# Third output-projection tile moved to the mean-statistics PSUM banks, and the final layer norm's second half brought forward on DVE, ACT and Pool

A Trainium2 kernel in raw Bass, reviewed for correctness before it was run.

## The reference

~~~python
import math
import jax, jax.numpy as jnp
from jax import lax
import numpy as np
D_MODEL = 1024
BATCH = 1
SEQ = 128
DEPTH = 2
DEC_BATCH = 1
DEC_SEQ = 512
PAST_LEN = 128
GRID_W = 64
N_MIXERS = 2
N_DA = (DEPTH + 1) // 2
N_ML = DEPTH // 2
DA_HEADS = 8
DA_DK = 64
DA_DV = 2 * DA_DK
DA_QK = DA_HEADS * 2 * DA_DK
DA_V = DA_HEADS * DA_DV
ML_HEADS = 4
ML_DK = D_MODEL // 2 // ML_HEADS
ML_DV = D_MODEL // ML_HEADS
ML_QK = ML_HEADS * ML_DK
ML_V = ML_HEADS * ML_DV
ML_GATES = 2 * 2 * ML_HEADS
ML_IN = 2 * ML_QK + 2 * ML_V + ML_GATES
ML_CHUNK = 64
CONV_W = 3
D_FF = 2816
Q_BLOCK = 128
ROPE_THETA = 10000.0
ALPHA = (2 * DEPTH) ** 0.25
BETA = (8 * DEPTH) ** -0.25
EPS = 1e-5
kernel_name = 'hybrid_diffattn_mlstm_dit_step'
def layer_norm(x, g, b):
    xf = x.astype(jnp.float32)
    mu = jnp.mean(xf, axis=-1, keepdims=True)
    var = jnp.mean(jnp.square(xf - mu), axis=-1, keepdims=True)
    return ((xf - mu) * lax.rsqrt(var + EPS) * g + b).astype(x.dtype)
def post_norm(x, y, g, b):
    return layer_norm(ALPHA * x + y, g, b)
def modulate(x, shift, scale):
    return x * (1 + scale) + shift
def dwconv3(x, w, b):
    L = x.shape[1]
    xp = jnp.pad(x, ((0, 0), (1, 1), (0, 0)))
    return xp[:, :L] * w[0] + xp[:, 1:L + 1] * w[1] + xp[:, 2:] * w[2] + b
def conv_ffn(h, w_up, conv_w, conv_b, w_down):
    u = dwconv3(h @ w_up, conv_w, conv_b)
    g, val = jnp.split(u, 2, axis=-1)
    return (jax.nn.silu(g) * val) @ w_down
def rope_2d(x):
    L = x.shape[1]
    rows = L // GRID_W
    row = jnp.repeat(jnp.arange(rows), GRID_W).astype(jnp.float32)
    col = jnp.tile(jnp.arange(GRID_W), rows).astype(jnp.float32)
    half = DA_DK // 2
    nf = half // 2
    inv = ROPE_THETA ** (-jnp.arange(nf, dtype=jnp.float32) / nf)
    def rot(xa, pos):
        ang = pos[:, None] * inv[None, :]
        cos = jnp.cos(ang)[None, :, None, None, :]
        sin = jnp.sin(ang)[None, :, None, None, :]
        x1, x2 = xa[..., :nf], xa[..., nf:]
        return jnp.concatenate([x1 * cos - x2 * sin, x2 * cos + x1 * sin], axis=-1)
    xf = x.astype(jnp.float32)
    return jnp.concatenate([rot(xf[..., :half], row), rot(xf[..., half:], col)], axis=-1).astype(x.dtype)
def da_project(h, w_qkv):
    B, L, _ = h.shape
    q, k, v = jnp.split(h @ w_qkv, [DA_QK, 2 * DA_QK], axis=-1)
    return (q.reshape(B, L, DA_HEADS, 2, DA_DK), k.reshape(B, L, DA_HEADS, 2, DA_DK),
            v.reshape(B, L, DA_HEADS, DA_DV))
def da_lambda(lam, layer):
    lam_init = 0.8 - 0.6 * math.exp(-0.3 * layer)
    lf = lam.astype(jnp.float32)
    lam_full = jnp.exp(jnp.sum(lf[0] * lf[1])) - jnp.exp(jnp.sum(lf[2] * lf[3])) + lam_init
    return lam_full, lam_init
def diff_attend(q, k, v, lam):
    B, Lq = q.shape[:2]
    nb = Lq // Q_BLOCK
    qb = jnp.moveaxis(q.reshape(B, nb, Q_BLOCK, DA_HEADS, 2, DA_DK), 1, 0)
    scale = DA_DK ** -0.5
    def block(qi):
        s = jnp.einsum('bqhmd,bkhmd->bhmqk', qi, k).astype(jnp.float32) * scale
        p = jax.nn.softmax(s, axis=-1)
        a = (p[:, :, 0] - lam * p[:, :, 1]).astype(v.dtype)
        return jnp.einsum('bhqk,bkhd->bqhd', a, v)
    o = lax.map(block, qb)
    return jnp.moveaxis(o, 0, 1).reshape(B, Lq, DA_HEADS, DA_DV)
def da_output(o, subln_w, lam_init, w_o):
    B, L = o.shape[:2]
    of = o.astype(jnp.float32)
    of = of * lax.rsqrt(jnp.mean(jnp.square(of), axis=-1, keepdims=True) + EPS) * subln_w
    of = of * (1.0 - lam_init)
    return of.astype(o.dtype).reshape(B, L, DA_V) @ w_o
def ml_project(h, w_in, conv_w, conv_b, b_gate):
    B, L, _ = h.shape
    qk, v, o, gates = jnp.split(h @ w_in, [2 * ML_QK, 2 * ML_QK + ML_V, 2 * ML_QK + 2 * ML_V], axis=-1)
    qk = jax.nn.silu(dwconv3(qk, conv_w, conv_b))
    q, k = jnp.split(qk, 2, axis=-1)
    q = q.reshape(B, L, ML_HEADS, ML_DK).transpose(0, 2, 1, 3)
    k = k.reshape(B, L, ML_HEADS, ML_DK).transpose(0, 2, 1, 3) * (ML_DK ** -0.5)
    v = v.reshape(B, L, ML_HEADS, ML_DV).transpose(0, 2, 1, 3)
    gates = (gates + b_gate).astype(jnp.float32).reshape(B, L, 2, 2, ML_HEADS)
    gates = jnp.transpose(gates, (2, 3, 0, 4, 1))
    ig = gates[:, 0]
    lf = jax.nn.log_sigmoid(gates[:, 1])
    return q, k, v, o, ig, lf
def mlstm_scan(q, k, v, ig, lf, C0, n0, m0):
    B, H, L, _ = q.shape
    nc = L // ML_CHUNK
    def chunks(x):
        x = x.astype(jnp.float32).reshape((B, H, nc, ML_CHUNK) + x.shape[3:])
        return jnp.moveaxis(x, 2, 0)
    tril = jnp.tril(jnp.ones((ML_CHUNK, ML_CHUNK), dtype=bool))
    def step(carry, inp):
        C, n, m = carry
        qc, kc, vc, ic, fc = inp
        b = jnp.cumsum(fc, axis=-1)
        intra = jnp.where(tril, b[..., :, None] - b[..., None, :] + ic[..., None, :], -jnp.inf)
        inter = b + m[..., None]
        m_row = jnp.maximum(inter, jnp.max(intra, axis=-1))
        w_intra = jnp.exp(intra - m_row[..., None])
        w_inter = jnp.exp(inter - m_row)
        s = jnp.einsum('bhtd,bhsd->bhts', qc, kc) * w_intra
        num = w_inter[..., None] * jnp.einsum('bhtd,bhde->bhte', qc, C) + jnp.einsum('bhts,bhse->bhte', s, vc)
        den = w_inter * jnp.einsum('bhtd,bhd->bht', qc, n) + jnp.sum(s, axis=-1)
        h = num / jnp.maximum(jnp.abs(den), jnp.exp(-m_row))[..., None]
        b_last = b[..., -1]
        dec = b_last[..., None] - b + ic
        m_new = jnp.maximum(b_last + m, jnp.max(dec, axis=-1))
        w_s = jnp.exp(dec - m_new[..., None])
        carry_w = jnp.exp(b_last + m - m_new)
        C_new = carry_w[..., None, None] * C + jnp.einsum('bhs,bhsd,bhse->bhde', w_s, kc, vc)
        n_new = carry_w[..., None] * n + jnp.einsum('bhs,bhsd->bhd', w_s, kc)
        return (C_new, n_new, m_new), h
    carry0 = (C0.astype(jnp.float32), n0.astype(jnp.float32), m0.astype(jnp.float32))
    (C, n, m), h = lax.scan(step, carry0, (chunks(q), chunks(k), chunks(v), chunks(ig), chunks(lf)))
    h = jnp.moveaxis(h, 0, 2).reshape(B, H, L, ML_DV)
    return h, C, n, m
def ml_bidir(q, k, v, ig, lf, C0, n0, m0):
    hf, Cf, nf, mf = mlstm_scan(q, k, v, ig[0], lf[0], C0[:, 0], n0[:, 0], m0[:, 0])
    rev = lambda x: jnp.flip(x, axis=2)
    hb, Cb, nb, mb = mlstm_scan(rev(q), rev(k), rev(v), rev(ig[1]), rev(lf[1]), C0[:, 1], n0[:, 1], m0[:, 1])
    h = hf + rev(hb)
    return h, jnp.stack([Cf, Cb], axis=1), jnp.stack([nf, nb], axis=1), jnp.stack([mf, mb], axis=1)
def ml_output(h, o, norm_w, w_out):
    B, H, L, _ = h.shape
    mu = jnp.mean(h, axis=-1, keepdims=True)
    var = jnp.mean(jnp.square(h - mu), axis=-1, keepdims=True)
    hn = (h - mu) * lax.rsqrt(var + EPS) * norm_w.astype(jnp.float32)[:, None, :]
    hn = hn.transpose(0, 2, 1, 3).reshape(B, L, ML_V).astype(o.dtype)
    return (jax.nn.sigmoid(o) * hn) @ w_out
def setup_inputs(seed: int = 0) -> dict:
    key = jax.random.key(seed)
    ks = jax.random.split(key, 32)
    nrm = lambda k, shape, s: jax.random.normal(k, shape, jnp.float32) * s
    ada_b = jnp.concatenate([nrm(ks[6], (DEPTH, 2, 2 * D_MODEL), 0.02),
                             1.0 + nrm(ks[7], (DEPTH, 2, D_MODEL), 0.02)], axis=-1).reshape(DEPTH, 6 * D_MODEL)
    ib = nrm(ks[16], (N_ML, 2, 1, ML_HEADS), 0.1)
    fb = jnp.linspace(3.0, 6.0, ML_HEADS, dtype=jnp.float32)[None, None, None, :] + nrm(ks[17], (N_ML, 2, 1, ML_HEADS), 0.1)
    ml_b_gate = jnp.concatenate([ib, fb], axis=2).reshape(N_ML, ML_GATES)
    return {
        'x_prompt': nrm(ks[0], (BATCH, SEQ, D_MODEL), 1.0),
        'x_sample': nrm(ks[1], (DEC_BATCH, DEC_SEQ, D_MODEL), 1.0),
        'c': nrm(ks[2], (DEC_BATCH, D_MODEL), 1.0),
        'cache_k': nrm(ks[3], (DEC_BATCH, N_DA, PAST_LEN, DA_HEADS, 2, DA_DK), 1.0),
        'cache_v': nrm(ks[4], (DEC_BATCH, N_DA, PAST_LEN, DA_HEADS, DA_DV), 1.0),
        'state_C': nrm(ks[24], (DEC_BATCH, N_ML, 2, ML_HEADS, ML_DK, ML_DV), 0.5),
        'state_n': nrm(ks[25], (DEC_BATCH, N_ML, 2, ML_HEADS, ML_DK), 0.5),
        'state_m': nrm(ks[26], (DEC_BATCH, N_ML, 2, ML_HEADS), 1.0),
        'c_ctx': nrm(ks[5], (D_MODEL,), 1.0),
        'ada_w': nrm(ks[8], (DEPTH, D_MODEL, 6 * D_MODEL), 0.02),
        'ada_b': ada_b,
        'ln_g': 1.0 + nrm(ks[9], (DEPTH, 2, D_MODEL), 0.02),
        'ln_b': nrm(ks[10], (DEPTH, 2, D_MODEL), 0.02),
        'da_w_qkv': nrm(ks[11], (N_DA, D_MODEL, 2 * DA_QK + DA_V), D_MODEL ** -0.5),
        'da_lam': nrm(ks[12], (N_DA, 4, DA_DK), 0.1),
        'da_subln': 1.0 + nrm(ks[13], (N_DA, DA_DV), 0.02),
        'da_w_o': nrm(ks[14], (N_DA, DA_V, D_MODEL), BETA * DA_V ** -0.5),
        'ml_w_in': nrm(ks[15], (N_ML, D_MODEL, ML_IN), D_MODEL ** -0.5),
        'ml_conv_w': nrm(ks[18], (N_ML, CONV_W, 2 * ML_QK), 0.5),
        'ml_conv_b': nrm(ks[19], (N_ML, 2 * ML_QK), 0.02),
        'ml_b_gate': ml_b_gate,
        'ml_norm_w': 1.0 + nrm(ks[20], (N_ML, ML_HEADS, ML_DV), 0.02),
        'ml_w_out': nrm(ks[21], (N_ML, ML_V, D_MODEL), BETA * ML_V ** -0.5),
        'ffn_w_up': nrm(ks[22], (DEPTH, D_MODEL, 2 * D_FF), D_MODEL ** -0.5),
        'ffn_conv_w': nrm(ks[23], (DEPTH, CONV_W, 2 * D_FF), 0.5),
        'ffn_conv_b': nrm(ks[27], (DEPTH, 2 * D_FF), 0.02),
        'ffn_w_down': nrm(ks[28], (DEPTH, D_FF, D_MODEL), BETA * D_FF ** -0.5),
    }
def reference(x_prompt, x_sample, c, cache_k, cache_v, state_C, state_n, state_m, c_ctx,
              ada_w, ada_b, ln_g, ln_b, da_w_qkv, da_lam, da_subln, da_w_o,
              ml_w_in, ml_conv_w, ml_conv_b, ml_b_gate, ml_norm_w, ml_w_out,
              ffn_w_up, ffn_conv_w, ffn_conv_b, ffn_w_down):
    cond_p = jax.nn.silu(c_ctx)
    cond_s = jax.nn.silu(c)
    xp, xs = x_prompt, x_sample
    bp = x_prompt.shape[0]
    new_k, new_v, new_C, new_n, new_m = [], [], [], [], []
    for i in range(DEPTH):
        j = i // N_MIXERS
        mod_p = jnp.split(cond_p @ ada_w[i] + ada_b[i], 6, axis=-1)
        mod_s = jnp.split((cond_s @ ada_w[i] + ada_b[i])[:, None, :], 6, axis=-1)
        hp = modulate(xp, mod_p[0], mod_p[1])
        hs = modulate(xs, mod_s[0], mod_s[1])
        if i % N_MIXERS == 0:
            lam, lam_init = da_lambda(da_lam[j], i)
            qp, kp, vp = da_project(hp, da_w_qkv[j])
            yp = da_output(diff_attend(qp, kp, vp, lam), da_subln[j], lam_init, da_w_o[j])
            new_k.append(kp)
            new_v.append(vp)
            qs, ks_, vs = da_project(hs, da_w_qkv[j])
            k_all = jnp.concatenate([cache_k[:, j], rope_2d(ks_)], axis=1)
            v_all = jnp.concatenate([cache_v[:, j], vs], axis=1)
            ys = da_output(diff_attend(rope_2d(qs), k_all, v_all, lam), da_subln[j], lam_init, da_w_o[j])
        else:
            qp, kp, vp, op, igp, lfp = ml_project(hp, ml_w_in[j], ml_conv_w[j], ml_conv_b[j], ml_b_gate[j])
            zC = jnp.zeros((bp, 2, ML_HEADS, ML_DK, ML_DV), jnp.float32)
            zn = jnp.zeros((bp, 2, ML_HEADS, ML_DK), jnp.float32)
            zm = jnp.zeros((bp, 2, ML_HEADS), jnp.float32)
            hpm, Cp, npn, mpm = ml_bidir(qp, kp, vp, igp, lfp, zC, zn, zm)
            yp = ml_output(hpm, op, ml_norm_w[j], ml_w_out[j])
            new_C.append(Cp)
            new_n.append(npn)
            new_m.append(mpm)
            qs, ks_, vs, os_, igs, lfs = ml_project(hs, ml_w_in[j], ml_conv_w[j], ml_conv_b[j], ml_b_gate[j])
            hsm, _, _, _ = ml_bidir(qs, ks_, vs, igs, lfs, state_C[:, j], state_n[:, j], state_m[:, j])
            ys = ml_output(hsm, os_, ml_norm_w[j], ml_w_out[j])
        xp = post_norm(xp, mod_p[2] * yp, ln_g[i, 0], ln_b[i, 0])
        xs = post_norm(xs, mod_s[2] * ys, ln_g[i, 0], ln_b[i, 0])
        hp = modulate(xp, mod_p[3], mod_p[4])
        hs = modulate(xs, mod_s[3], mod_s[4])
        fp = conv_ffn(hp, ffn_w_up[i], ffn_conv_w[i], ffn_conv_b[i], ffn_w_down[i])
        fs = conv_ffn(hs, ffn_w_up[i], ffn_conv_w[i], ffn_conv_b[i], ffn_w_down[i])
        xp = post_norm(xp, mod_p[5] * fp, ln_g[i, 1], ln_b[i, 1])
        xs = post_norm(xs, mod_s[5] * fs, ln_g[i, 1], ln_b[i, 1])
    return (xp, xs, jnp.stack(new_k, axis=1), jnp.stack(new_v, axis=1), jnp.stack(new_C, axis=1), jnp.stack(new_n, axis=1), jnp.stack(new_m, axis=1))
_drawn_inputs = setup_inputs
def setup_inputs(seed=0):
    import zlib
    import numpy as np
    out = dict(_drawn_inputs(seed))
    spreads = {}
    factors = {'state_n': 5.782,
     'state_m': 3.403,
     'da_subln': 4.433,
     'ml_norm_w': 8.0,
     'ffn_conv_b': 5.196}
    for name, (base, spread) in spreads.items():
        noise = np.random.default_rng([zlib.crc32(name.encode()), seed]).standard_normal(out[name].shape)
        drawn = base * np.exp(spread * noise) if base else spread * noise
        out[name] = __import__('jax').numpy.asarray(drawn.astype(out[name].dtype))
    for name, factor in factors.items():
        out[name] = (out[name] * factor).astype(out[name].dtype)
    return out
~~~

## The kernel before

This version passed the check below.

Parts that the change does not touch are left out, as marked.

~~~python
import math
from contextlib import ExitStack
import numpy as np
import concourse.bass as bass
from concourse import mybir
F32 = mybir.dt.float32
F32R = mybir.dt.float32r
ALU = mybir.AluOpType
ACT = mybir.ActivationFunctionType
AX = mybir.AxisListType
P = 128
D = 1024
KT = D // P
CTX, LAT = 128, 512
PAST = 128
C0, L0 = 0, CTX
TP = CTX + LAT
HALF = TP // 2
DFF = 2816
GH = DFF // P // 2
WMAX = GH * P
DA_HEADS, DK = 8, 64
ML_HEADS, MDK, MDV = 4, 128, 256
GRID_W = 64
DEPTH = 2
ALPHA = (2 * DEPTH) ** 0.25
EPS = 1e-5
LAM_INIT = 0.8 - 0.6 * math.exp(-0.3 * 0)
QSCALE = DK ** -0.5
KSCALE = MDK ** -0.5
NMOD = 6 * KT
NB = 10
NP = 6
NF = DEPTH * NMOD // 4 - NB
AS = 11
FS = 4
RUN = 7
PAD = 30
V_ADAB = 0
V_LNG = V_ADAB + DEPTH * NMOD
V_LNB = V_LNG + DEPTH * 2 * KT
V_FCW = V_LNB + DEPTH * 2 * KT
V_FCB = V_FCW + DEPTH * 2 * 3 * 2 * GH
V_MCW = V_FCB + DEPTH * 2 * 2 * GH
V_MCB = V_MCW + 3 * KT
V_SUB = V_MCB + KT
V_MNW = V_SUB + 1
V_N0 = V_MNW + KT
V_M0 = V_N0 + 2 * ML_HEADS
V_BG = V_M0 + 2 * ML_HEADS
V_LAM = V_BG + 16
V_COND = V_LAM + 4 * DK
NV = V_COND + 2 * KT
U_QKV = 0
U_WO = U_QKV + 3 * DA_HEADS
U_FFN0 = U_WO + KT
U_MLIN = U_FFN0 + 2 * (2 * GH + KT)
U_MLOUT = U_MLIN + 6 * ML_HEADS
U_FFN1 = U_MLOUT + KT
U_END = U_FFN1 + 2 * (2 * GH + KT)
MCOP = 3 * DA_HEADS + 4 * GH
RUNS = (0, 2, 3, 5)
LAST = KT - 1
CUT = 6
LEAD = 2
ORDER = (0, 1, 5, 2, 3, 6, 4, 7)
SIDE = (5, 6, 7)
ADDS = LAST
SQS = KT + 2
HALVES = (1, 0)
PART = {1: ((HALF, TP, 1),), 0: ((C0, L0, 0), (L0, HALF, 1))}
PIECES = ((0, 0, L0, 0, 0), (0, L0, HALF, L0, 1), (1, 0, HALF, HALF, 1))
SPANS = ((C0, C0 + CTX, 0), (L0, L0 + LAT, 1))
# ... lines 74 to 87 left out
USE = _turn_uses()
QT = (4, 0, 1, 2, 3)
# ... lines 90 to 95 left out
QKV_ORDER = [at for _, at in sorted((_qkv_unit(what, h), 3 * h + c) for h in range(DA_HEADS) for c, what in enumerate("qkv"))]
GROWS = 100
GR = 36
# ... lines 99 to 115 left out
MUSE = _ml_uses()
# ... lines 117 to 121 left out
ML_ORDER = [at for _, at in sorted((_ml_unit(what, h), 6 * h + c) for h in range(ML_HEADS)
                                   for c, what in enumerate(("q", "k", "v0", "v1", "o0", "o1")))]
GCOL = ((0, 4), (32, 12), (64, 0), (96, 8))
def hybrid_step(nc, a, o):
    ctx = ExitStack()
    with ctx:
        def sb(name, shape, dt=F32, scope=ctx):
            return scope.enter_context(nc.sbuf_tensor(name, shape, dt))
        def ps(name, shape, scope=ctx):
            return scope.enter_context(nc.psum_tensor(name, shape, F32))
        def sem(name):
            return ctx.enter_context(nc.semaphore(name))
        X = sb("X", [P, KT, TP])
# ... lines 135 to 182 left out
        with ExitStack() as s:
            O32 = sb("O32", [P, KT, TP], F32, s)
            v32 = sb("v32", [P, TP], F32, s)
            KW = TP + PAST
            KW = TP + PAST
# ... lines 188 to 330 left out
        def _(sp):
            sp.dma_start(vec[:, :], a["vecs"]).then_inc(vec_in, 16)
            sp.dma_start(ident[:, :], a["mats"][:, 0]).then_inc(const_in, 16)
            away = [0]
            def load(src, pair, k, width, first=False):
                if not first:
                    sp.wait_ge(w_lo, 2 * pair + (k - 1 - 2 * away[0]))
                sp.dma_start(wraw[k][:, 0:width], src).then_inc(w_landed[k], 16)
            def load_ada(units):
                for u in units:
# ... lines 341 to 351 left out
            def load_last():
                for u in range(4 * (NB - NP)):
# ... lines 354 to 360 left out
                    elif u == 4:
                        sp.wait_ge(w_lo, U_WO + 1)
                    else:
                        sp.wait_ge(lw_used, u - 4)
# ... lines 365 to 458 left out
        def _(pool):
# ... lines 460 to 462 left out
            def split_run(base, n, width):
                def body(i):
                    for k in range(2):
                        pool.wait_ge(w_hi, 2 * i + (base + k + 1 - 2 * away[0]))
                        nc.gpsimd.tensor_tensor(wlo[k][:, 0:width], wraw[k][:, 0:width],
                                                whi[k][:, 0:width].bitcast(F32), ALU.subtract).then_inc(w_lo, 1)
                loop(pool, n // 2, body)
            def split_ffn(base, n, first):
                b = base + 2 * GH + KT
                for j in range(KT):
                    if j == 0:
                        pool.wait_ge(w_lo, base + first + 1 - 2 * away[0])
                    else:
                        split_one(base + first + j, D)
# ... lines 477 to 480 left out
                out_split(b + 2 * GH, n, WMAX, 0)
            def output_lo(src, h_inst, n, early):
                def body(j):
                    pool.wait_ge(h_hi, KT * h_inst + j + 1)
                    lo, x, hi = (t[:, bass.ds(j, 1), :].rearrange("p a t -> p (a t)") for t in (Hl, src, Hh))
                    nc.gpsimd.tensor_tensor(lo, x, hi.bitcast(F32), ALU.subtract).then_inc(o_ready, 1)
                loop(pool, early, body)
                pool.wait_ge(part_hi, n + 1)
                nc.gpsimd.tensor_tensor(wlo[0][:, 0:CUT * P], wraw[0][:, 0:CUT * P], whi[0][:, 0:CUT * P].bitcast(F32),
                                        ALU.subtract).then_inc(part_lo, 1)
                for j in range(early, KT):
                    pool.wait_ge(h_hi, KT * h_inst + j + 1)
                    nc.gpsimd.tensor_tensor(Hl[:, j, :], src[:, j, :], Hh[:, j, :].bitcast(F32), ALU.subtract).then_inc(o_ready, 1)
            def out_split(base, n, width, first):
                for i in range(first, KT):
                    k = i % 2
                    c0 = CUT * P if i == first == 2 else 0
                    pool.wait_ge(w_hi, base + i + 1 - 2 * away[0])
                    nc.gpsimd.tensor_tensor(wlo[k][:, c0:width], wraw[k][:, c0:width],
                                            whi[k][:, c0:width].bitcast(F32), ALU.subtract).then_inc(w_lo, 1)
                    if i >= 3:
                        add_square(n, i - 2)
            def add_square(n, j):
                pool.wait_ge(sq_ready, SQS * n + j + 1)
                if j == 1:
                    if n:
                        pool.wait_ge(va_done, 2 * n)
                    nc.gpsimd.tensor_tensor(ss[:, :], sqj[0][:, :], sqj[1][:, :], ALU.add).then_inc(ss_ready, 1)
                else:
                    pool.wait_ge(ss_ready, ADDS * n + j - 1)
                    nc.gpsimd.tensor_tensor(ss[:, :], ss[:, :], sqj[j % 2][:, :], ALU.add).then_inc(ss_ready, 1)
            def add_half(n, i):
                c = cols_of(HALVES[i])
                pool.wait_ge(sq_ready, SQS * n + KT - 2 + 2 * i + 1)
                pool.wait_ge(ss_ready, ADDS * n + KT - 3 + i)
                nc.gpsimd.tensor_tensor(ss[:, c], ss[:, c], sqj[0][:, c], ALU.add).then_inc(ss_ready, 1)
            def split_spare(base, k):
                pool.wait_ge(w_hi, base + k + 1 - 2 * away[0])
                nc.gpsimd.tensor_tensor(wnl[k][:, :], wraw[k][:, 0:D], wnh[k][:, :].bitcast(F32), ALU.subtract).then_inc(w_lo, 1)
            def h_lo(n):
                for i, h in enumerate(HALVES):
                    c = cols_of(h)
                    for j in range(KT):
                        pool.wait_ge(hh_hi, KT * (2 * n + i) + j + 1)
                        nc.gpsimd.tensor_tensor(Hl[:, j, c], h32[j % 2][:, c], Hh[:, j, c].bitcast(F32), ALU.subtract).then_inc(hh_lo, 1)
                        if i == j == 0:
# ... lines 527 to 530 left out
            def split_one(v, width):
                pool.wait_ge(w_hi, v + 1 - 2 * away[0])
                nc.gpsimd.tensor_tensor(wlo[v % 2][:, 0:width], wraw[v % 2][:, 0:width],
                                        whi[v % 2][:, 0:width].bitcast(F32), ALU.subtract).then_inc(w_lo, 1)
            split_one(0, D)
            split_one(1, D)
            for j in range(KT):
                pool.wait_ge(h_hi, j + 1)
                nc.gpsimd.tensor_scalar(X[:, j, :], X[:, j, :], ALPHA, None, ALU.mult).then_inc(x_scaled, 1)
            split_run(U_QKV + 2, 3 * DA_HEADS, D)
            output_lo(O32, 1, 0, KT)
            out_split(U_WO, 0, D, 2)
            split_spare(U_FFN0, 0)
            add_half(0, 0)
            split_spare(U_FFN0, 1)
            h_lo(0)
            away[0] += 1
            split_ffn(U_FFN0, 1, 4)
            add_half(1, 0)
            split_one(U_MLIN, D)
            h_lo(1)
            pool.wait_ge(w_lo, U_MLIN + 2 - 2 * away[0])
            for j in range(KT):
                split_one(U_MLIN + 2 + j, D)
                residual(j)
            split_run(U_MLIN + 2 + KT, 6 * ML_HEADS - 2 - KT, D)
            split_run(U_MLOUT, 2, D)
            output_lo(O32m, 2, 1, CUT)
            out_split(U_MLOUT, 2, D, 2)
            split_spare(U_FFN1, 0)
            add_half(2, 0)
            split_spare(U_FFN1, 1)
            h_lo(2)
            away[0] += 1
            split_ffn(U_FFN1, 3, 4)
            add_half(3, 0)
            add_half(3, 1)
            pool.wait_ge(mur_ready, 1)
            c = cols_of(HALVES[1])
            for j in SIDE:
                x = X[:, j, c]
                nc.gpsimd.tensor_tensor(x, x, ss[:, c], ALU.subtract)
                pool.drain()
                if j == SIDE[0]:
                    pool.wait_ge(rstd_ready, 8)
                nc.gpsimd.tensor_tensor(x, x, rs[:, HALVES[1], :], ALU.mult).then_inc(side_ready, 1)
        @block.tensor
        def _(pe):
            mm = nc.tensor.matmul
            away = [0]
            def tile(pair, k, ks, n_k=KT, src=None, pairs=1, read=None, spare=None, terms=(0, 1, 2), weights=None, halves=(0, 1),
                     done=tile_done, out=None):
                v = 2 * pair + k
                hi, lo = src or (Hh, Hl)
                out = pj[k if pairs == 2 else 0] if out is None else out
                if weights:
                    pe.wait_ge(*weights)
                elif ks[0] == 0 and terms[0] == 0:
                    pe.wait_ge(w_lo, v + (1 - 2 * away[0]))
                if ks[0] == 0 and terms[0] == 0:
                    if read is None and (not isinstance(v, int) or v > 0):
                        read = (pj_copied, v)
                    if read:
                        pe.wait_ge(*read)
                for j in ks:
                    wh, wl = (w[:, j * P:(j + 1) * P] for w in spare or (whi[k], wlo[k]))
                    for n in terms:
                        w, x = ((wh, hi), (wl, hi), (wh, lo))[n]
                        for c in halves:
                            last = mm(out[:, c, 0:HALF], w, x[:, j, c * HALF:(c + 1) * HALF],
                                      start=(j == 0 and n == 0), stop=(j == n_k - 1 and n == 2))
                if ks[-1] == n_k - 1 and terms[-1] == 2 and done is not None:
                    last.then_inc(done, 1)
                return last
            FULL = range(KT)
            def first_pair(pair, ready, base, inst, js=FULL, reads=((), ())):
                for j in js:
                    pe.wait_ge(h_hi, KT * inst + j + 1)
# ... lines 609 to 648 left out
            def mean_stats(n, i):
                c = HALVES[i]
                pe.wait_ge(sx_half, 2 * n + i + 1)
                if n:
                    pe.wait_ge(rstd_psum, 2 * n)
                mm(st_mu[:, c, 0:HALF], mean_w[:, :], sx[:, cols_of(c)], start=True, stop=True).then_inc(mu_done, 1)
            def square_stats(n, i):
                c = HALVES[i]
                pe.wait_ge(ss_half, 2 * n + i + 1)
                mm(st_va[:, c, 0:HALF], mean_w[:, :], ss[:, cols_of(c)], start=True, stop=True).then_inc(va_done, 1)
            def last_pair(pair, n, n_k, src, added):
                c = HALVES[0]
                for k in range(2):
# ... lines 662 to 863 left out
            ada_block(5)
            qkv(2, [5, 6])
            for h in range(DA_HEADS - 1):
                head(h)
            last_head(DA_HEADS - 1)
            def out_unit(k, ks):
                if k:
                    pe.wait_ge(exp_ready, 5 * DA_HEADS)
                for j in ks:
                    pe.wait_ge(h_hi, KT + j + 1)
                    tile(U_WO // 2, k, [j], pairs=2, read=(pj_added, 2), terms=(0, 1))
                    pe.wait_ge(o_ready, j + 1)
                    done = tile(U_WO // 2, k, [j], pairs=2, terms=(2,))
                return done
            last_turn()
            out_unit(1, [0])
            turn(DA_HEADS - 1, 4)
            out_unit(1, [1, 2])
            values_lat(DA_HEADS - 1)
            out_unit(1, [3, 4])
            rms(DA_HEADS - 1)
            pe.wait_ge(lmods_ready, 1)
            out_unit(0, range(CUT)).then_inc(part_used, 1)
            out_unit(1, [5, 6])
            out_unit(0, [6])
            def project_rest(base, n, added):
                v = base // 2 + 1
                tile(v, 0, range(CUT), pairs=2, read=(pj_added, added + 3), weights=(part_lo, n + 1))
                tile(v, 0, range(CUT, KT), pairs=2, weights=(w_lo, base + 3 - 2 * away[0]))
                tile(v, 1, FULL, pairs=2, read=(pj_added, added + 4))
                for k in range(2):
                    tile(base // 2 + 2, k, FULL, pairs=2, read=(pj_added, added + 4 + k + 1))
                last_pair(base // 2 + 3, 2 * n, KT, (Hh, Hl), added)
            first_pair(U_WO // 2, o_ready, 0, 1, js=(7,))
            project_rest(U_WO, 0, 0)
            ffn(0, U_FFN0, 0)
            flatT = mT[:, :, :].rearrange("p a b -> p (a b)")
            flatO = mO[:, :, :].rearrange("p a b -> p (a b)")
            def m_wait(use):
                if MUSE[use] > 0:
                    pe.wait_ge(mt_free, MUSE[use])
            def unit(what, h, ks, terms=(0, 1, 2), read=None, halves=(0, 1), done=tile_done):
                v = U_MLIN + _ml_unit(what, h)
                tile(v // 2, v % 2, ks, read=read or (pj_copied, MCOP + _ml_unit(what, h)), terms=terms, halves=halves, done=done)
            def gates(j, terms, c):
                for n in terms:
                    x, w = ((Hh, wgh), (Hh, wgl), (Hl, wgh))[n]
                    last = mm(mS[0:GROWS, c, 0:HALF], w[:, j, :], x[:, j, c * HALF:(c + 1) * HALF],
                              start=(j == 0 and n == 0), stop=(j == KT - 1 and n == 2))
                return last
            def rows(h, d):
                pe.wait_ge(a_ready, 1)
                m_wait(("a", 2 * h + d))
                r = slice(32 * d, 32 * d + ML_HEADS)
                pick_h = ident[r, 32 * d + h:32 * d + h + 1].to_broadcast([ML_HEADS, P])
                mm(flatT[:, 0:LAT], pick_h, Ar[r, L0:L0 + LAT], start=True, stop=True)
                mm(flatT[:, LAT:LAT + P], pick_h, Ar[r, C0:C0 + CTX], start=True, stop=True).then_inc(mt_full, 1)
            def gate_tables():
                pe.wait_ge(gx_ready, 1)
# ... lines 923 to 1001 left out
            def m_head(h):
# ... lines 1003 to 1054 left out
                if last:
# ... lines 1056 to 1061 left out
                    m_turn(h, 3)
                    out(0, range(1, CUT)).then_inc(part_used, 1)
                    m_turn(h, 4)
                    out(1, range(0, 2))
# ... lines 1066 to 1110 left out
        def _(act):
            fn = nc.scalar.activation
            away = [0]
            def split(pair, k, width=D, guard=True, free=None):
                act.wait_ge(w_landed[k], 16 * (pair + (1 - away[0])))
                if guard:
                    act.wait_ge(tile_done, 2 * pair + k - 1 if free is None else free)
                nc.scalar.copy(whi[k][:, 0:width], wraw[k][:, 0:width]).then_inc(w_hi, 1)
            def evac(pair, k, dst, pairs=1, src=None):
                act.wait_ge(tile_done, 2 * pair + k + 1)
                src = pj[k if pairs == 2 else 0] if src is None else src
                nc.scalar.copy(dst.rearrange("p (a b) -> p a b", a=2), src[:, :, 0:HALF]).then_inc(pj_copied, 1)
            def split_spare(base, k):
                act.wait_ge(w_landed[k], 16 * (base // 2 + 1 - away[0]))
                nc.scalar.copy(wnh[k][:, :], wraw[k][:, 0:D]).then_inc(w_hi, 1)
            def square(n, j):
                act.wait_ge(pj_added, 2 + KT * RUNS[n] + j + 1)
                if j >= 2:
                    act.wait_ge(ss_ready, ADDS * n + max(1, j - 2))
                fn(sqj[j % 2][:, :], X[:, j, :], ACT.Square).then_inc(sq_ready, 1)
            def square_half(n, j, i):
# ... lines 1132 to 1135 left out
                else:
                    act.wait_ge(pj_added, 2 + KT * RUNS[n] + j + 1)
                fn(sqj[j % 2][:, c], X[:, j, c], ACT.Square).then_inc(sq_ready, 1)
            def mean_square(n, i):
                c = HALVES[i]
                act.wait_ge(mu_done, 2 * n + i + 1)
                fn(rs[:, c, :], st_mu[:, c, 0:HALF], ACT.Square).then_inc(musq_ready, 1)
            def rstd(n, i):
                c = HALVES[i]
                act.wait_ge(var_ready, 2 * n + i + 1)
                fn(rs[:, c, :], sx[:, cols_of(c)], ACT.Ln)
                act.drain()
                fn(rs[:, c, :], rs[:, c, :], ACT.Exp, scale=-0.5).then_inc(rstd_ready, 1)
                act.drain()
                nc.scalar.copy(st_va[:, c, 0:HALF], rs[:, c, :]).then_inc(rstd_psum, 1)
            def h_tile(n, i, j):
# ... lines 1152 to 1156 left out
                for t0, t1, m in PART[HALVES[i]]:
                    fn(h32[j % 2][:, t0:t1], X[:, j, t0:t1], ACT.Identity, scale=la[:, j, m:m + 1], bias=lb[:, j, m:m + 1])
                act.drain()
                nc.scalar.copy(Hh[:, j, c], h32[j % 2][:, c]).then_inc(hh_hi, 1)
            def y_tile(n, i, j):
                c = cols_of(HALVES[i])
                if i and j in SIDE:
                    act.wait_ge(side_ready, j - SIDE[0] + 1)
                else:
                    act.wait_ge(xn_ready, KT * (2 * n + i) + j + 1)
                fn(X[:, j, c], X[:, j, c], ACT.Identity, scale=xa[:, j:j + 1], bias=xb[:, j:j + 1]).then_inc(y_ready, 1)
            def norm(n, out, spare=None, first=None, order=range(KT)):
                nc.scalar.preload_act_table_set("natural_log_exp_and_others")
                if spare is not None:
                    split_spare(spare, 0)
                square_half(n, LAST - 1, 0)
                square_half(n, LAST, 0)
                if spare is not None:
                    split_spare(spare, 1)
                mean_square(n, 0)
                rstd(n, 0)
                if first is not None:
                    split(first // 2, first % 2)
                out(n, 0, 0)
                square_half(n, LAST - 1, 1)
                out(n, 0, 1)
                out(n, 0, 2)
                square_half(n, LAST, 1)
                out(n, 0, 3)
                mean_square(n, 1)
                out(n, 0, 4)
                out(n, 0, 5)
                out(n, 0, 6)
                out(n, 0, 7)
                rstd(n, 1)
                for j in order:
                    out(n, 1, j)
            def part_split(base, n):
                act.wait_ge(w_landed[0], 16 * (base // 2 + 2 - away[0]))
                act.wait_ge(part_used, n + 1)
                nc.scalar.copy(whi[0][:, 0:CUT * P], wraw[0][:, 0:CUT * P]).then_inc(part_hi, 1)
            def acc_tiles(base, n, width, parted=False):
                for j in range(KT - 2):
                    if parted and j == 0:
                        act.wait_ge(tile_done, base + 1)
                        nc.scalar.copy(whi[0][:, CUT * P:D], wraw[0][:, CUT * P:D]).then_inc(w_hi, 1)
                    else:
                        split(base // 2 + j // 2 + 1, j % 2, width)
                    square(n, j)
            def out_tiles(base, width=D, last_width=D):
                def body(i):
                    for k in range(2):
                        split(base // 2 + i + 1, k, width)
                loop(act, KT // 2 - 1, body)
                if last_width:
                    for k in range(2):
                        split(base // 2 + KT // 2, k, last_width)
            def ffn(layer, base):
                for half in range(2):
                    b = base + half * (2 * GH + KT)
                    cnt = (2 * layer + half) * GH
                    if half == 0:
                        away[0] += 1
                    def body(i, width=D, norm=None):
                        if norm == 0:
                            act.wait_ge(w_hi, b + 5 - 2 * away[0])
                        if not isinstance(i, int) or cnt + i > 0:
                            act.wait_ge(conv_ready, 2 * cnt + 2 * i)
# ... lines 1225 to 1311 left out
            def values_hi(h):
# ... lines 1313 to 1315 left out
                nc.scalar.copy(Vh[h % 2][:, 5, :], t[:, 4, :]).then_inc(v_hi, 1)
            def output_hi(src, done, tiles, per=1):
                for j in tiles:
                    act.wait_ge(done, j // per + 1)
                    nc.scalar.copy(Hh[:, j, :], src[:, j, :]).then_inc(h_hi, 1)
            def o_out(h, span, w):
                act.wait_ge(o_full, 2 * h + w + 1)
# ... lines 1323 to 1326 left out
            def rms(h):
                act.wait_ge(t_full, USE["r", h] + 1)
                fn(rs[:, :, :], psT[:, :, 0:HALF], ACT.Ln, scale=1.0 / P, bias=EPS).then_inc(t_free, 1)
                act.drain()
                fn(rs[:, :, :], rs[:, :, :], ACT.Exp, scale=-0.5).then_inc(rms_ready, 1)
            def head(h):
                prev = h > 0
# ... lines 1334 to 1479 left out
            def m_load_c(h):
                act.dma_start(c0[:, :, :], a["state_C"][:, h]).then_inc(c0_in, 16)
            def m_c_hi(h):
                act.wait_ge(c0_in, 16 * (h + 1))
                nc.scalar.copy(mCh[:, :, :], c0[:, :, :]).then_inc(mc_hi, 1)
            def m_states(h):
                act.wait_ge(mt_full, MUSE["n", h] + 1)
# ... lines 1487 to 1501 left out
            def m_rstd(h):
                act.wait_ge(mt_full, MUSE["s", h] + 1)
                fn(rs[:, :, :], mT[:, :, 0:HALF], ACT.Ln, scale=1.0 / MDV, bias=EPS).then_inc(mt_free, 1)
                act.drain()
                fn(rs[:, :, :], rs[:, :, :], ACT.Exp, scale=-0.5).then_inc(mrstd, 1)
            def m_sigmoid(t):
                act.drain()
# ... lines 1509 to 1583 left out
            def gate_exps():
# ... lines 1585 to 1589 left out
                fn(gr[1][:, C0:C0 + CTX], Ar[0:GR, C0:C0 + CTX], ACT.Exp, bias=gnb[0:GR, :]).then_inc(gx_ready, 1)
            act.wait_ge(w_hi, U_MLIN + 2 - 2 * away[0])
            mevac("q", 0, sx[:, :])
            act.wait_ge(ax_ready, 1)
# ... lines 1594 to 1619 left out
        def _(dve):
# ... lines 1621 to 1652 left out
            def mod(layer, which):
                at = layer * NMOD + which * KT
                return mods[:, at:at + KT, :]
            def coefficients(ln, shift=None, scale=None):
                at = (2 * ln[0] + ln[1]) * KT
                g, b = vec[:, V_LNG + at:V_LNG + at + KT], vec[:, V_LNB + at:V_LNB + at + KT]
                if shift is None:
                    ts(xa[:, :], g, 1.0, None, ALU.mult)
                    ts(xb[:, :], b, 1.0, None, ALU.mult)
                    dve.drain()
                    return
                ts(xa[:, :], g, ALPHA, None, ALU.mult)
                ts(xb[:, :], b, ALPHA, None, ALU.mult)
                ts(la[:, :, :], scale, 1.0, None, ALU.add)
                dve.drain()
                tt(lb[:, :, :], la[:, :, :], b[:, :, None].to_broadcast([P, KT, 2]), ALU.mult)
                dve.drain()
                tt(lb[:, :, :], lb[:, :, :], shift, ALU.add)
                tt(la[:, :, :], la[:, :, :], g[:, :, None].to_broadcast([P, KT, 2]), ALU.mult)
                dve.drain()
            def split_away(layer, k):
                dve.wait_ge(wc_landed[k], 16 * (layer + 1))
                ts(wch[k][:, :], wcr[k][:, :], 1.0, None, ALU.mult)
                dve.drain()
                tt(wcl[k][:, :], wcr[k][:, :], wch[k][:, :].bitcast(F32), ALU.subtract).then_inc(wc_lo, 1)
            def gated(base, gate, acc):
                if acc:
                    nc.vector.memset(sx[:, :], 0.0)
                    dve.drain()
                def tile(j, k):
                    dve.wait_ge(tile_done, base + j + 1)
                    for bank, c0, c1, at, m in PIECES:
                        x = X[:, bass.ds(j, 1), at:at + c1 - c0].rearrange("p a t -> p (a t)")
                        gt = mods[:, bass.ds(gate + j, 1), m]
                        last = stt(out=x, in0=pj[k][:, bank, c0:c1], scalar=gt, in1=x, op0=ALU.mult, op1=ALU.add)
                    last.then_inc(pj_added, 1)
                if not acc:
                    def body(i):
                        for k in range(2):
                            tile(2 * i + k, k)
                        dve.drain()
                    loop(dve, KT // 2, body)
                    return
                for j in range(KT - 2):
                    tile(j, j % 2)
                    dve.drain()
                    tt(sx[:, 0:TP], sx[:, 0:TP], X[:, j, :], ALU.add)
                    dve.drain()
                    if base in (U_WO, U_MLOUT) and j in (2, 3):
                        split_away(int(base == U_MLOUT), j - 2)
            def layer_norm(n, base, gate, third=None):
                def add_half(j, i):
                    c = HALVES[i]
                    if i:
                        dve.wait_ge(tile_done, base + j + 1)
                    else:
                        dve.wait_ge(half_done, 2 * n + j % 2 + 1)
                    for bank, c0, c1, at, m in PIECES:
                        if bank == c:
                            x = X[:, j, at:at + c1 - c0]
                            last = stt(out=x, in0=pj[j % 2][:, bank, c0:c1], scalar=mods[:, gate + j, m:m + 1], in1=x, op0=ALU.mult,
                                       op1=ALU.add)
                    last.then_inc(pj_added if i else half_added, 1)
                    dve.drain()
                    s = sx[:, cols_of(c)]
                    last = tt(s, s, X[:, j, cols_of(c)], ALU.add)
                    if j == LAST:
                        last.then_inc(sx_half, 1)
                    dve.drain()
                def square_sum(i):
                    c = cols_of(HALVES[i])
                    dve.wait_ge(ss_ready, ADDS * n + KT - 2 + i)
                    dve.wait_ge(sq_ready, SQS * n + KT + 2 * i)
                    tt(ss[:, c], ss[:, c], sqj[LAST % 2][:, c], ALU.add).then_inc(ss_half, 1)
                def variance(i):
                    c = HALVES[i]
                    s = sx[:, cols_of(c)]
                    dve.wait_ge(va_done, 2 * n + i + 1)
                    dve.wait_ge(musq_ready, 2 * n + i + 1)
                    stt(out=s, in0=rs[:, c, :], scalar=-1.0, in1=st_va[:, c, 0:HALF], op0=ALU.mult, op1=ALU.add)
                    dve.drain()
                    ts(s, s, 0.0, EPS, ALU.max, ALU.add).then_inc(var_ready, 1)
                def centre(j, i):
                    c = HALVES[i]
                    x = X[:, j, cols_of(c)]
                    tt(x, x, st_mu[:, c, 0:HALF], ALU.subtract)
                def scale(j, i):
                    c = HALVES[i]
                    x = X[:, j, cols_of(c)]
                    tt(x, x, st_va[:, c, 0:HALF], ALU.mult).then_inc(xn_ready, 1)
                add_half(LAST - 1, 0)
                add_half(LAST, 0)
                square_sum(0)
                dve.wait_ge(musq_ready, 2 * n + 1)
                centre(0, 0)
                variance(0)
                centre(1, 0)
                centre(2, 0)
                add_half(LAST - 1, 1)
                centre(3, 0)
                dve.drain()
                dve.wait_ge(rstd_psum, 2 * n + 1)
                scale(0, 0)
                scale(1, 0)
                scale(2, 0)
                centre(4, 0)
                scale(3, 0)
                add_half(LAST, 1)
                scale(4, 0)
                centre(5, 0)
                square_sum(1)
                dve.drain()
                scale(5, 0)
                centre(6, 0)
                dve.drain()
                scale(6, 0)
                centre(7, 0)
                dve.drain()
                scale(7, 0)
                variance(1)
                if n == 3:
                    nc.vector.tensor_copy(ss[:, cols_of(HALVES[1])], st_mu[:, HALVES[1], 0:HALF]).then_inc(mur_ready, 1)
                tiles = KT if n < 3 else SIDE[0]
                for j in range(tiles + LEAD):
                    if j == LEAD:
                        dve.wait_ge(rstd_psum, 2 * n + 2)
                    if j >= LEAD:
                        scale(j - LEAD, 1)
                    if j < tiles:
                        centre(j, 1)
                    if j > 0:
                        dve.drain()
                if third is not None:
                    k = third % 2
                    dve.wait_ge(w_landed[k], 16 * (third // 2 - n // 2))
                    dve.wait_ge(tile_done, base + KT - 1 + k)
                    ts(whi[k][:, 0:D], wraw[k][:, 0:D], 1.0, None, ALU.mult).then_inc(w_hi, 1)
                    dve.drain()
                    tt(wlo[k][:, 0:D], wraw[k][:, 0:D], whi[k][:, 0:D].bitcast(F32), ALU.subtract).then_inc(w_lo, 1)
            def conv(c, f, tap, bias):
                ts(c[:, :], f[:, :], tap[1], bias, ALU.mult, ALU.add)
                dve.drain()
                for t0, t1 in ((C0, L0), (L0, TP)):
                    stt(out=c[:, t0 + 1:t1], in0=f[:, t0:t1 - 1], scalar=tap[0], in1=c[:, t0 + 1:t1], op0=ALU.mult, op1=ALU.add)
                dve.drain()
                for t0, t1 in ((C0, L0), (L0, TP)):
                    last = stt(out=c[:, t0:t1 - 1], in0=f[:, t0 + 1:t1], scalar=tap[2], in1=c[:, t0:t1 - 1], op0=ALU.mult, op1=ALU.add)
                return last
            def ffn(layer, base):
                for half in range(2):
# ... lines 1803 to 1836 left out
                    gated(b + 2 * GH, layer * NMOD + 5 * KT, half == 1)
            nc.vector.memset(xa[:, :], 0.0).then_inc(pj_added, 1)
            nc.vector.memset(xb[:, :], 0.0).then_inc(pj_added, 1)
            dve.wait_ge(const_in, 16)
            pad_cond(condp)
# ... lines 1842 to 2030 left out
            def gate_rows():
                dve.wait_ge(g_copied, 1)
                stt(out=gr[2], in0=gr[0], scalar=-1.0, in1=gr[0], op0=ALU.mult, op1=ALU.max).then_inc(ax_ready, 1)
                m_conv(0, 0)
                dve.wait_ge(ln_ready, 1)
# ... lines 2036 to 2149 left out
            def m_c_lo(h):
                dve.wait_ge(mc_hi, h + 1)
                tt(mCl[:, :, :], c0[:, :, :], mCh[:, :, :].bitcast(F32), ALU.subtract).then_inc(c0_split, 1)
            def m_weights(h):
                dve.wait_ge(mt_full, MUSE["k", h] + 1)
# ... lines 2155 to 2163 left out
            def last_centre(h):
                dve.wait_ge(mt_full, MUSE["c", h] + 1)
                for w, done in enumerate((mlast_centred, mt_free)):
                    x = hO[:, w, :].rearrange("p (a b) -> p a b", a=2)
                    stt(out=x, in0=mT[:, :, 0:HALF], scalar=-1.0 / MDV, in1=x, op0=ALU.mult, op1=ALU.add).then_inc(done, 1)
                dve.drain()
            def last_final(h):
# ... lines 2171 to 2307 left out
_OUTS = {"yT": (P, KT, TP), "cache_kT": (DA_HEADS, P, CTX), "cache_vT": (DA_HEADS, P, CTX),
         "state_C": (2 * ML_HEADS, P, MDV), "state_n": (P, 2 * ML_HEADS), "state_m": (2 * ML_HEADS,)}
def kernel(**inputs):
# ... lines 2311 to 2314 left out
    a = {n[3:]: nc.dram_tensor(n, v.shape, F32, kind="ExternalInput").ap() for n, v in arrays.items()}
    o = {n: nc.dram_tensor(f"out_{n}", s, F32, kind="ExternalOutput").ap() for n, s in _OUTS.items()}
# ... lines 2317 to 2325 left out
~~~

## The change

The third unit of each output projection (`U_WO`, `U_MLOUT`) is accumulated in `st_mu`, which is idle then, so PE need not wait for DVE to empty `pj[0]`; the fifth unit can then start as soon as tile 0 has been added. In the last layer norm, DVE copies the second half's mean to `ss` and computes its variance before centring tiles 6 and 7 of the first half. ACT takes `rstd(3, 1)` before its last two first-half outputs. Pool does all three subtractions of its side tiles first, then drains and waits once, then does the three multiplications.

~~~diff
--- before.py
+++ after.py
@@ -569,11 +569,12 @@
             c = cols_of(HALVES[1])
             for j in SIDE:
                 x = X[:, j, c]
                 nc.gpsimd.tensor_tensor(x, x, ss[:, c], ALU.subtract)
-                pool.drain()
-                if j == SIDE[0]:
-                    pool.wait_ge(rstd_ready, 8)
+            pool.drain()
+            pool.wait_ge(rstd_ready, 8)
+            for j in SIDE:
+                x = X[:, j, c]
                 nc.gpsimd.tensor_tensor(x, x, rs[:, HALVES[1], :], ALU.mult).then_inc(side_ready, 1)
         @block.tensor
         def _(pe):
             mm = nc.tensor.matmul
@@ -887,13 +888,13 @@
             out_unit(1, [5, 6])
             out_unit(0, [6])
             def project_rest(base, n, added):
                 v = base // 2 + 1
-                tile(v, 0, range(CUT), pairs=2, read=(pj_added, added + 3), weights=(part_lo, n + 1))
-                tile(v, 0, range(CUT, KT), pairs=2, weights=(w_lo, base + 3 - 2 * away[0]))
+                tile(v, 0, range(CUT), read=(), weights=(part_lo, n + 1), out=st_mu)
+                tile(v, 0, range(CUT, KT), weights=(w_lo, base + 3 - 2 * away[0]), out=st_mu)
                 tile(v, 1, FULL, pairs=2, read=(pj_added, added + 4))
                 for k in range(2):
-                    tile(base // 2 + 2, k, FULL, pairs=2, read=(pj_added, added + 4 + k + 1))
+                    tile(base // 2 + 2, k, FULL, pairs=2, read=(pj_added, added + (3, 6)[k]))
                 last_pair(base // 2 + 3, 2 * n, KT, (Hh, Hl), added)
             first_pair(U_WO // 2, o_ready, 0, 1, js=(7,))
             project_rest(U_WO, 0, 0)
             ffn(0, U_FFN0, 0)
@@ -1185,11 +1186,14 @@
                 out(n, 0, 3)
                 mean_square(n, 1)
                 out(n, 0, 4)
                 out(n, 0, 5)
+                if n == 3:
+                    rstd(n, 1)
                 out(n, 0, 6)
                 out(n, 0, 7)
-                rstd(n, 1)
+                if n < 3:
+                    rstd(n, 1)
                 for j in order:
                     out(n, 1, j)
             def part_split(base, n):
                 act.wait_ge(w_landed[0], 16 * (base // 2 + 2 - away[0]))
@@ -1678,14 +1682,15 @@
             def gated(base, gate, acc):
                 if acc:
                     nc.vector.memset(sx[:, :], 0.0)
                     dve.drain()
-                def tile(j, k):
+                def tile(j, k, src=None):
                     dve.wait_ge(tile_done, base + j + 1)
+                    src = pj[k] if src is None else src
                     for bank, c0, c1, at, m in PIECES:
                         x = X[:, bass.ds(j, 1), at:at + c1 - c0].rearrange("p a t -> p (a t)")
                         gt = mods[:, bass.ds(gate + j, 1), m]
-                        last = stt(out=x, in0=pj[k][:, bank, c0:c1], scalar=gt, in1=x, op0=ALU.mult, op1=ALU.add)
+                        last = stt(out=x, in0=src[:, bank, c0:c1], scalar=gt, in1=x, op0=ALU.mult, op1=ALU.add)
                     last.then_inc(pj_added, 1)
                 if not acc:
                     def body(i):
                         for k in range(2):
@@ -1693,9 +1698,9 @@
                         dve.drain()
                     loop(dve, KT // 2, body)
                     return
                 for j in range(KT - 2):
-                    tile(j, j % 2)
+                    tile(j, j % 2, st_mu if j == 2 and base in (U_WO, U_MLOUT) else None)
                     dve.drain()
                     tt(sx[:, 0:TP], sx[:, 0:TP], X[:, j, :], ALU.add)
                     dve.drain()
                     if base in (U_WO, U_MLOUT) and j in (2, 3):
@@ -1758,21 +1763,34 @@
                 centre(4, 0)
                 scale(3, 0)
                 add_half(LAST, 1)
                 scale(4, 0)
-                centre(5, 0)
-                square_sum(1)
-                dve.drain()
-                scale(5, 0)
-                centre(6, 0)
-                dve.drain()
-                scale(6, 0)
-                centre(7, 0)
-                dve.drain()
-                scale(7, 0)
-                variance(1)
                 if n == 3:
+                    square_sum(1)
+                    centre(5, 0)
+                    dve.drain()
+                    scale(5, 0)
+                    dve.wait_ge(va_done, 8)
                     nc.vector.tensor_copy(ss[:, cols_of(HALVES[1])], st_mu[:, HALVES[1], 0:HALF]).then_inc(mur_ready, 1)
+                    variance(1)
+                    centre(6, 0)
+                    dve.drain()
+                    scale(6, 0)
+                    centre(7, 0)
+                    dve.drain()
+                    scale(7, 0)
+                else:
+                    centre(5, 0)
+                    square_sum(1)
+                    dve.drain()
+                    scale(5, 0)
+                    centre(6, 0)
+                    dve.drain()
+                    scale(6, 0)
+                    centre(7, 0)
+                    dve.drain()
+                    scale(7, 0)
+                    variance(1)
                 tiles = KT if n < 3 else SIDE[0]
                 for j in range(tiles + LEAD):
                     if j == LEAD:
                         dve.wait_ge(rstd_psum, 2 * n + 2)
~~~

## The check

The check is the build for the chip, then a run in the instruction-level simulator with its race detector on. The run must end, and the outputs must be finite and agree with the reference within bounds. The ways it can end:

A. it passes
B. a data race: two accesses to the same memory (SBUF, PSUM or DRAM) that nothing orders, a PSUM bank conflict among them
C. a semaphore race: a wait that different increments can meet, or an increment or clear that is not ordered with a wait and can change what the wait sees
D. deadlock or hang: instructions wait on each other for ever, whether the build finds the cycle, the simulator stops, or the run times out
E. NaN or inf turns up in an output or on the way
F. wrong values: finite, but they differ from the reference by more than the check allows
G. a read of memory that was never written or still holds another tile's data, or an access out of bounds
H. the build refuses the kernel: no space, an operand or instruction that the hardware rules do not allow, or a check of the builder such as low-precision accumulation
I. the chip stops the program with an error

## The review, before the run

**`st_mu` as a projection target.** `read=()` is falsy, so `tile` skips the read wait, and the weights are still guarded by `part_lo` and `w_lo`. Only the second call reaches `ks[-1] == n_k - 1`, so `tile_done` rises once. Each half starts in its own bank with `start=True`. DVE reads `st_mu` only for `j == 2` at the two projection bases, matching PE.
- Later overwrite: `mean_stats` waits for `sx_half`, which DVE raises after tile 2's read and several drains. Safe.
- Earlier users: on the attention side, `first_pair(..., js=(7,))` comes first and waits for the last `h_hi`. That value depends on the last head's normalised output, so PSUM shared with attention has been read. The mLSTM call is not shown; it should have the same chain.

**`pj` counts.** Two memsets give `pj_added` = 2, so tile j is added at `added + 3 + j`.
- Unit 3 goes to `pj[1]` and needs tile 1: `added + 4`. Correct.
- Unit 4 goes to `pj[0]`, last used by tile 0: `added + 3`. Correct.
- Unit 5 needs tile 3: `added + 6`. Correct.
- Units 6 and 7 still follow tiles 4 and 5 in the same buffers.

**Deadlock in the last norm.** DVE's `square_sum(1)` waits for `sq_ready` 40 and `ss_ready` 28. ACT reaches `square_half(n, LAST, 1)` after outputs 0 to 2, whose scales come earlier on DVE. `variance(1)` needs `va_done` 8 and `musq_ready` 8; ACT runs `mean_square(3, 1)` after output 3. `rstd(3, 1)` then waits for `var_ready` 8, after output 5, whose `scale(5, 0)` precedes the variance. No cycle.

**`ss`, `rs`, `st_va`, Pool.** `dve.wait_ge(va_done, 8)` keeps the copy into `ss` behind PE's read of the sum of squares. Pool's subtractions follow `mur_ready`, which follows the squares of tiles 6 and 7. One drain separates all subtractions from the multiplications, and `side_ready` still rises in order 5, 6, 7. ACT writes `st_va` bank 0 while DVE scales from bank 1.

**Least trusted place: the copy from `st_mu` to `ss`.** `mean_square(3, 1)` on ACT reads `st_mu[:, 0, 0:HALF]`. DVE's `tensor_copy(ss[...], st_mu[:, HALVES[1], 0:HALF])` reads the same bank and partitions.
- Before, the copy followed `variance(1)`, whose `dve.wait_ge(musq_ready, 2 * n + i + 1)` put it after ACT's read. Now only `va_done` 8 stands before it, and the `musq_ready` wait comes after.
- `va_done` 8 leads back to `ss_half` 8, then `sq_ready` 40, which is ACT's `square_half(3, 7, 1)`. ACT executes output 3 and `mean_square(3, 1)` after that. No visible edge therefore orders ACT's read before DVE's copy.
- PE's write of the mean is covered by `va_done` if `mean_stats` precedes `square_stats`, so the value should be right. The two reads are what is unordered.
- The Trainium skill's page "PSUM — Partial Sum Buffer" says two engines on one bank and quadrant collide even when both only read. The first half respects this: `dve.wait_ge(musq_ready, 2 * n + 1)` stands before `centre(0, 0)`, although `mu_done` would suffice for the data alone.
- In time, ACT's square probably ends before the copy, since DVE still has a sum, a centre, a drain and a scale to do. A check based on ordering can object; one based on overlap, or only on pairs with a write, would not.

The remedy would be a `musq_ready` 8 wait before the copy.

**Numerics and build.** Arithmetic is unchanged, shapes match, DVE takes one PSUM input per instruction, and Pool touches only SBUF.

Chances: A 0.42, B 0.47, C 0.02, D 0.03, E 0.01, F 0.02, G 0.01, H 0.01, I 0.01.
Forecast: B

## The result

The version failed with a data race.

~~~text
PsumBankConflict: PSUM bank conflict (core 0): DVE READ(st_mu) and the earlier Activation READ(st_mu) both use PSUM bank 4, partitions 0-31, and nothing orders them: the earlier instruction is Activation instruction #1081 and engine DVE is only synchronized with Activation instructions through #1079. Two engines may not access one 2048-byte PSUM bank within the same 32-partition quadrant at the same time, reads included and whether or not their bytes overlap (here partitions 0-127 on Activation and 0-127 on DVE): the bank is one single-ported RAM per partition and the hardware does not arbitrate. On trn2 the NEFF runs to completion and NRT reports TRAINIUM_NC_ERROR_TYPE_PSUM_COLLISION (NRT_EXEC_COMPLETED_WITH_ERR, code 1004), a colliding read can return corrupted data and a colliding Activation or DVE write is mostly dropped; measured for every pairing of a PE write, an Activation read or write and a DVE read or write in one block, clean across quadrants and across banks. Order the two with a semaphore wait, or put them on different banks. (neuron-cc's scheduler fences such pairs, in a pass concourse does not run; Tile serializes the accesses to each PSUM bank.)
Prior Instruction I-13604 : ACT Activation wait:S[mu_done]>=8 out=[dt.float32@rs_set:[[640, 128], [1, 320]]] in=[dt.float32@st_mu_set:[[1024, 128], [1, 320]], 0, 1, 0] func=ActivationFunctionType.Square  update:S[musq_ready]++1
Current Instruction I-16414 : DVE TensorCopy wait:S[va_done]>=8 out=[dt.float32@ss_set:[[640, 128], [1, 320]]] in=[dt.float32@st_mu_set:[[1024, 128], [1, 320]]]  update:S[mur_ready]++1
~~~

## The repair

A later version passed the same check. Against the failing version:

~~~diff
--- before.py
+++ after.py
@@ -1764,18 +1764,19 @@
                 scale(3, 0)
                 add_half(LAST, 1)
                 scale(4, 0)
                 if n == 3:
                     square_sum(1)
                     centre(5, 0)
                     dve.drain()
                     scale(5, 0)
                     dve.wait_ge(va_done, 8)
+                    dve.wait_ge(musq_ready, 8)
                     nc.vector.tensor_copy(ss[:, cols_of(HALVES[1])], st_mu[:, HALVES[1], 0:HALF]).then_inc(mur_ready, 1)
                     variance(1)
                     centre(6, 0)
                     dve.drain()
                     scale(6, 0)
                     centre(7, 0)
                     dve.drain()
                     scale(7, 0)
                 else:
~~~

## Why

The fault is one missing order between two reads of `st_mu`, bank `HALVES[1]` = 0 of that tensor, in the last layer norm (`n == 3`).

The first read is on ACT. `mean_square(3, 1)` waits with `act.wait_ge(mu_done, 2 * n + i + 1)`, which is 8, and squares `st_mu[:, c, 0:HALF]`. This is the message's prior instruction: `wait:S[mu_done]>=8`, `func=ActivationFunctionType.Square`, `update:S[musq_ready]++1`.

The second read is on DVE: `nc.vector.tensor_copy(ss[:, cols_of(HALVES[1])], st_mu[:, HALVES[1], 0:HALF])`, now directly behind `dve.wait_ge(va_done, 8)`. This is the message's current instruction.

In the version before, the copy followed `variance(1)`. That helper waits for `va_done` 8 and for `musq_ready` 8, and `musq_ready` is raised by the very Square in question (two per norm, four norms, 8 in all). The change moved the copy in front of `variance(1)` and kept only the first of the two waits as an explicit line.

`va_done` 8 does not imply ACT's read:
- PE raises it in `square_stats(3, 1)`, which waits for `ss_half` 8, raised by DVE itself in `square_sum(1)`.
- `square_sum(1)` waits for `sq_ready` 10·3 + 8 + 2 = 40. Each norm raises it ten times, six in `acc_tiles` and four by `square_half`, so 40 is `square_half(3, 7, 1)`.
- After that square, ACT's code order is `out(n, 0, 3)`, then `mean_square(n, 1)`.
- The route through Pool reaches back further still: its last `add_half` waits for `sq_ready` 39.

The tool names the Square as Activation #1081. If `out` here is `y_tile`, with its single activation, #1080 is that output and #1079 the last square. This fits "only synchronized with Activation instructions through #1079". That `y_tile` is the function passed is inferred from its `SIDE` branch; the call is not among the printed lines.

Data order is not the issue. Both sides only read. ACT waits for PE's write of the mean through `mu_done` 8; for the copy, `va_done` 8 covers that write if PE runs `mean_stats(3, 1)` before `square_stats(3, 1)`, and those calls are not among the printed lines. The detector objects because two engines read one single-ported bank with nothing ordering them.

**The repair** adds one line, `dve.wait_ge(musq_ready, 8)`, before the copy. The eighth increment comes from ACT's Square on completion, so DVE now starts its read after that one has ended. This cures the conflict; it does not merely silence the check.

It cannot form a cycle. ACT reaches `mean_square(3, 1)` after output 3, whose `scale(3, 0)` is earlier on DVE. The mean needs `sx_half` from `add_half(LAST, 1)`, also earlier on DVE. The wait also costs little: `variance(1)`, right after the copy, asks for the same value.

The repair touches nothing else. The projection unit in `st_mu`, the new `pj_added` counts, the earlier `rstd(3, 1)` and Pool's regrouped subtractions all remain in the version that passed, so none of them is the cause.

The evidence does not settle whether the two reads would overlap in time.

## On a chip

It can do harm: the Trainium skill's page "PSUM — Partial Sum Buffer" reports that overlapping ACT and DVE reads of one bank and quadrant raised the collision error (status 1004) on every measured execute, mostly with wrong data for the readers. Here that would spoil the variance or the mean that Pool uses for tiles 5 to 7. Whether the two reads meet in time on a chip is shown by nothing above; the code only permits it.

## The review in hindsight

The review forecast B and named the exact pair. The deciding step was to ask what `variance(1)` had supplied to the copy that used to follow it, and to find the `musq_ready` wait now behind it. It then followed `va_done` 8 back to `sq_ready` 40 and saw that ACT runs output 3 and `mean_square(3, 1)` only later. The tool's #1079 against #1081 fits that chain, and the remedy it proposed is the repair.

One weakness is the 0.42 left on A, argued with "A check based on ordering can object; one based on overlap, or only on pairs with a write, would not." The kernel gave evidence on how strict to be: `dve.wait_ge(musq_ready, 2 * n + 1)` before `centre(0, 0)` orders two reads of `st_mu` where a wait on `mu_done` would have been enough for the data, as the review itself noted. The check was also stated to run a race detector, which points to ordering and not to luck of timing.

## What to carry to other kernels

When a statement is moved ahead of a helper, list every wait inside that helper and decide for each whether the statement still needs it. In PSUM this includes waits that carry no data: two engines reading one bank in one 32-partition quadrant need an order as much as a write and a read do. To test a remaining wait, follow its semaphore back to the last instruction of the other engine that it implies, and compare that with the instruction to be ordered, in that engine's code order.
